# A change to a kernel

A Trainium2 kernel in raw Bass. Each change is traced through the code before it is run; then its result is given, and at the end why.

## The inputs

From the reference program:

~~~python
D_MODEL = 2048
BATCH = 1
SEQ = 512
DEPTH = 1
DEC_BATCH = 8
DEC_SEQ = 8
PAST_LEN = 4096
PAGE_SIZE = 128
CONV_DIM = D_MODEL
CONV_WIDTH = 3
GLA_HEADS = 4
GLA_DK_TOT = D_MODEL // 2
GLA_DV_TOT = D_MODEL
GLA_DK = GLA_DK_TOT // GLA_HEADS
GLA_DV = GLA_DV_TOT // GLA_HEADS
GLA_RANK = 16
GLA_TAU = 16.0
GLA_CHUNK = 64
NORM_EPS = 1e-6
SPLITS = (D_MODEL, D_MODEL, CONV_DIM, CONV_DIM, CONV_DIM, CONV_DIM,
          GLA_DK_TOT, GLA_DK_TOT, GLA_DV_TOT, GLA_DV_TOT, GLA_RANK)
IN_WIDTH = 2 * D_MODEL + 4 * CONV_DIM + 2 * GLA_DK_TOT + 2 * GLA_DV_TOT + GLA_RANK
kernel_name = "hybrid_shortconv_gla_step"
_drawn_inputs = setup_inputs
def setup_inputs(seed: int = 0) -> dict:
    key = jax.random.key(seed)
    ks = jax.random.split(key, 16)
    f32 = jnp.float32
    x_prompt = jax.random.normal(ks[0], (BATCH, SEQ, D_MODEL), f32)
    x_sample = jax.random.normal(ks[1], (DEC_BATCH, DEC_SEQ, D_MODEL), f32)
    state_conv = jax.random.normal(ks[2], (DEPTH, DEC_BATCH, CONV_WIDTH - 1, CONV_DIM), f32)
    state_gla = 0.5 * jax.random.normal(ks[3], (DEPTH, DEC_BATCH, GLA_HEADS, GLA_DK, GLA_DV), f32)
    norm_g = 1.0 + 0.02 * jax.random.normal(ks[4], (DEPTH, D_MODEL), f32)
    w_in = jax.random.normal(ks[5], (DEPTH, D_MODEL, IN_WIDTH), f32) * D_MODEL ** -0.5
    conv_w = jax.random.normal(ks[6], (DEPTH, CONV_WIDTH, CONV_DIM), f32) * CONV_WIDTH ** -0.5
    w_alpha2 = jax.random.normal(ks[7], (DEPTH, GLA_RANK, GLA_DK_TOT), f32) * GLA_RANK ** -0.5
    b_alpha = 0.01 * jax.random.normal(ks[8], (DEPTH, GLA_DK_TOT), f32)
    gla_norm_g = 1.0 + 0.02 * jax.random.normal(ks[9], (DEPTH, GLA_DV), f32)
    w_branch_a = jax.random.normal(ks[10], (DEPTH, CONV_DIM, D_MODEL), f32) * CONV_DIM ** -0.5
    w_branch_b = jax.random.normal(ks[11], (DEPTH, GLA_DV_TOT, D_MODEL), f32) * GLA_DV_TOT ** -0.5
    w_out = jax.random.normal(ks[12], (DEPTH, D_MODEL, D_MODEL), f32) * D_MODEL ** -0.5
    final_norm_g = 1.0 + 0.02 * jax.random.normal(ks[13], (D_MODEL,), f32)
    return {"x_prompt": x_prompt, "x_sample": x_sample, "state_conv": state_conv,
            "state_gla": state_gla, "norm_g": norm_g, "w_in": w_in, "conv_w": conv_w,
            "w_alpha2": w_alpha2, "b_alpha": b_alpha, "gla_norm_g": gla_norm_g,
            "w_branch_a": w_branch_a, "w_branch_b": w_branch_b, "w_out": w_out,
            "final_norm_g": final_norm_g}
def setup_inputs(seed=0):
    import zlib
    import numpy as np
    out = dict(_drawn_inputs(seed))
    spreads = {}
    factors = {'b_alpha': 8.0, 'gla_norm_g': 8.0, 'final_norm_g': 2.773}
    for name, (base, spread) in spreads.items():
        noise = np.random.default_rng([zlib.crc32(name.encode()), seed]).standard_normal(out[name].shape)
        drawn = base * np.exp(spread * noise) if base else spread * noise
        out[name] = __import__('jax').numpy.asarray(drawn.astype(out[name].dtype))
    for name, factor in factors.items():
        out[name] = (out[name] * factor).astype(out[name].dtype)
    return out
~~~

## The kernel

This version passes the check below. Parts that the changes do not touch are left out, as marked.

~~~python
from contextlib import ExitStack
import concourse.bass as bass
from concourse import mybir
ALU = mybir.AluOpType
ACT = mybir.ActivationFunctionType
AX_X = mybir.AxisListType.X
F32 = mybir.dt.float32
F32R = mybir.dt.float32r
U8 = mybir.dt.uint8
P = 128
EPS = 1e-6
TAU = 16.0
# ... lines 13 to 28 left out
NPROD = len(PRODUCTS)
STORED = ("b11", "t3", "b21", "b22", "t1", "t2", "t4")
RING = 3
SOURCE = ("a11", "a21", "a11", "a12", "a21", "a12", "a22")
SLOTS = (("y11", 0, 1, "y21", 2, "y22", 3),
# ... lines 34 to 39 left out
FIRST = [(kind, m) for m in range(8) for kind in ("c", "x", "b", "g")]
FIRST += [("o", m) for m in range(8)]
FIRST += [("ga", m) for m in range(GATE_UNITS // 2, 8)] + [("gb", m) for m in range(8)]
PAIRS_G, PAIRS_B, PAIRS_O = len(FIRST), 8, 8
U_X = 4 * 8
PAIR_A, PAIR_B, PAIR_C = PAIRS_G, PAIRS_G + PAIRS_B, PAIRS_G + 2 * PAIRS_B
NPAIR = PAIR_C + PAIRS_O
# ... lines 47 to 51 left out
        (11, 6, 0, 8))
C_LO = ((2, 0, 3, 7), (4, 1, 0, 7), (5, 0, 7, 8), (6, 1, 7, 8), (7, 2, 7, 8), (8, 3, 0, 8), (9, 4, 7, 8), (10, 5, 0, 8),
        (11, 6, 0, 8))
# ... lines 55 to 60 stand in the diff
                  y_prompt, y_sample, new_conv_prompt, new_gla_prompt, new_conv_sample, new_gla_sample):
    D = x_prompt.shape[2]
    TP = x_prompt.shape[1]
    NS, LS = x_sample.shape[0], x_sample.shape[1]
    TS = NS * LS
    T = TP + TS
# ... lines 67 to 69 left out
    NT = TP // P
# ... lines 71 to 75 left out
    KH = KT // 2
    SCALED_BY_DVE, SCALED_BY_ACT = (3, 0, 1), (4, 2)
    HALF = T // 2
# ... lines 79 to 105 left out
    with ctx:
# ... lines 107 to 109 left out
        ctx.enter_context(nc.sbuf_tensor("arena", [P, arena_bytes // 4], F32))
# ... lines 111 to 124 left out
        HU = KH * P
        def piece(name, at, dt=F32):
            return nc.alloc_sbuf_tensor_at(name, [P, HU], dt, offset=at)
        piece_of = {"a11": [piece("pa11_0", raw_at[1]), piece("pa11_1", hi_at[1] + HU * 4)],
# ... lines 129 to 133 left out
        ring_lo = [piece(f"ring_lo{n}", ring_at[n] + HU * 4, F32R) for n in range(RING)]
# ... lines 135 to 137 left out
        state_3 = nc.alloc_sbuf_tensor_at("state_3", [P, KK, DV], F32, offset=gate_at)
        assert KK * DV <= 2 * T
        conv_state = nc.alloc_sbuf_tensor_at("conv_state", [P, KT, 2 * NS], F32, offset=gate_at)
        mix_at = cursor["at"]
        mix_tile = put("mix_tile", [P, 2, T], F32)
        u_row = nc.alloc_sbuf_tensor_at("u_row", [P, 2, TP + 2], F32, offset=mix_at)
        stat = put("stat", [P, 64], F32)
        eps = put("eps", [P, 1], F32)
        v2_at = cursor["at"]
        v2 = put("v2", [P, 2, DV], F32R)
        q_state = nc.alloc_sbuf_tensor_at("q_state", [P, DV], F32, offset=v2_at)
        nsq = put("nsq", [P, P], F32)
        pair = put("pair", [P, TS], F32)
        e5, v_2, v_3, e1 = (nc.alloc_sbuf_tensor_at(f"part{n}", [P, HALF], F32, offset=v2_at + n * HALF * 4)
                            for n in range(4))
        assert v2_at + 4 * HALF * 4 <= cursor["at"]
        parts = put("parts", [P, (PAIRS_O + 1) * (NT + 1)], F32)
        y_at = cursor["at"]
        act_y = put("act_y", [P, KT, 2, T], F32R)
        y_end = cursor["at"]
        y_f32 = nc.alloc_sbuf_tensor_at("y_f32", [P, KT, 2, T], F32, offset=y_at)
        g_at = cursor["at"]
        act_x = put("act_x", [P, 4, 2, KH, HALF], F32R)
        x_f32 = nc.alloc_sbuf_tensor_at("x_f32", [P, 4, 2, KH, HALF], F32, offset=g_at)
        QUARTER = 2 * KH * HALF * 4
# ... lines 163 to 165 left out
        out_rows = nc.alloc_sbuf_tensor_at("out_rows", [P, PLACES, OUT_N + 2 * P], F32, offset=g_at + 2 * QUARTER)
        back_y = nc.alloc_sbuf_tensor_at("back_y", [P, PLACES, NT + 1, T], F32,
                                         offset=y_at + (KH * 2 * T + HALF) * 4)
        back_x = nc.alloc_sbuf_tensor_at("back_x", [P, AWAY - PLACES, NT + 1, 2 * P], F32,
                                         offset=g_at + 3 * QUARTER)
# ... lines 171 to 227 left out
        acc = [ctx.enter_context(nc.psum_tensor(f"acc{n}", [P, 1024], F32)) for n in range(2)]
        bank = ctx.enter_context(nc.psum_tensor("bank", [P, 4, 512], F32))
# ... lines 230 to 238 left out
        S = {}
# ... lines 240 to 249 left out
        act_self, dve_self, passed = sem("act_self"), sem("dve_self"), sem("passed")
# ... lines 251 to 273 left out
        piece_in = {"a11": [sem(f"a11_in{n}") for n in range(2)], "a22": [sem(f"a22_in{n}") for n in range(2)],
                    "a21": [sem("a21_in")] * 2, "a12": [sem("a12_in")] * 2}
        PER_BUF = {"a11": 2, "a22": 2, "a21": 1, "a12": 1}
        w_sum, part_hi, part_lo, prod_done = (sem(n) for n in ("w_sum", "part_hi", "part_lo", "prod_done"))
# ... lines 278 to 280 left out
        part_saved, c11_read, c12_read, c22_read, c21_act, c21_dve = (
# ... lines 282 to 291 left out
        x_row_in = [sem(f"x_row_in{n}") for n in range(PLACES)]
        out_turned, out_sum, squared, weighted, mean_sq, rms_out = (
            sem(n) for n in ("out_turned", "out_sum", "squared", "weighted", "mean_sq", "rms_out"))
        away_out, back_in = sem("away_out"), sem("back_in")
        y_rstd, y_dve, y_act, y_out_sp, y_out = (
# ... lines 297 to 303 left out
        EARLY, LATE = range(NT - 1, NT + 1), range(0, NT - 1)
# ... lines 305 to 316 left out
        def wait_turn(eng, s, value):
            eng.wait_ge(s, value)
            eng.sem_inc(passed, 1)
        def load_unit(sp, u, src, par):
            if u >= 2:
                wait_turn(sp, lo_ready, u - 1 + START)
            k, c = src.shape[1], src.shape[2]
            sp.dma_start(raw[par][:, :].rearrange("p (k c) -> p k c", k=k), src).then_inc(raw_in[par], 16)
        def round_hi(act, u, par, turns):
# ... lines 326 to 330 left out
            nc.scalar.activation(w_hi[par][:, :], raw[par][:, :], ACT.Copy).then_inc(hi_ready, 1)
# ... lines 332 to 349 left out
        def psum_of(u):
            if u % 2 == 0:
                return [bank[:, n, 0:HALF] for n in range(3)]
            return [bank[:, 3, 0:HALF], acc[0][:, 0:HALF], acc[0][:, 512:512 + HALF]]
# ... lines 354 to 363 left out
        def kind_of(u):
            return FIRST[u][0] if u < PAIR_A else "branch" if u < PAIR_C else "out"
        by_act = [kind_of(u) in ("c", "ga", "gb", "out") for u in range(NPAIR)]
        def c21_done(u):
            if PAIR_A <= u < PAIR_C:
                return mixed[1], u + 1 - PAIR_A
            return (c21_act, sum(by_act[:u + 1])) if by_act[u] else (c21_dve, u + 1 - sum(by_act[:u + 1]))
        closing = [u < PAIR_A and FIRST[u][0] in ("g", "o") for u in range(NPAIR)]
        def closed_before(u):
            return sum(closing[:u])
        def gates_before(u, par):
            return sum(FIRST[v][0] in ("ga", "gb") for v in range(par, u, 2))
# ... lines 376 to 383 stand in the diff
            return slot_of(SLOTS[3][p], 1, True)[:, k, :]
        def way(n):
# ... lines 386 to 396 left out
        def c_split(order, p):
            return 4 + 2 * NPROD + MADE + max(n for n, c in enumerate(order) if c[1] == p) + 1
        def landed(p):
            return 16 * (2 + 2 * (p in AHEAD[0]) + 1 + (p in SPLIT_WAY or p == 1))
        def place(m):
            return (m + 1) % PLACES
        def rows_of(m, tiles, n0=0, n1=2):
            ap = out_rows[:, place(m), 0:OUT_N].rearrange("p (t c) -> p t c", c=2 * P)
            return ap[:, tiles[0]:tiles[-1] + 1, n0 * P:n1 * P]
# ... lines 406 to 415 stand in the diff
        def _(sp):
            sp.dma_start(ident[:, :], const_f32[:, 0:P]).then_inc(ident_in, 16)
            sp.dma_start(g_rows[0:1, :], norm_g[0:1, :]).then_inc(g_in, 16)
            sp.dma_start(x_rows[:, 0, :], x_prompt[0, 0:P, :]).then_inc(x_in[0], 16)
            for t in range(1, NT):
                sp.dma_start(x_rows[:, t, :], x_prompt[0, t * P:(t + 1) * P, :]).then_inc(x_in[t], 16)
                if t == 2:
                    sp.wait_ge(zeroed, 1)
                    sp.dma_start(raw[0][:, :].rearrange("p (k c) -> p k c", k=KT)[:, :, 0:RANK],
                                 w_in_k[:, :, c_lr:c_lr + RANK]).then_inc(raw_in[0], 16)
            sp.dma_start(x_rows[0:TS, NT, :], xs_rows).then_inc(x_in[NT], 16)
# ... lines 427 to 435 left out
            def load_piece(u, name):
                half = (name in ("a12", "a22")) * 1
                c = tiles_of(u)[name in ("a21", "a22")] * P
                if u < PAIR_A:
                    c += {"c": c_cc, "x": c_cx, "b": c_cb, "g": c_cg, "o": c_gg, "ga": c_ga, "gb": c_gb}[FIRST[u][0]]
                    src = w_in_h[half][:, :, c:c + P]
                else:
                    src = (w_a_h, w_b_h, w_o_h)[phase_of(u) - 1][half][:, :, c:c + P]
                sp.dma_start(piece_of[name][u % 2][:, :].rearrange("p (k c) -> p k c", k=KH), src
                             ).then_inc(piece_in[name][u % 2], 16)
            def load_operand(f, p):
                slot = SLOTS[f + 1][p]
                if f == 2:
                    if p in SPLIT_WAY:
                        sp.wait_ge((t3_out, t2_out)[SPLIT_WAY.index(p)], 32 * (PAIRS_B - 1))
                        for b in range(2):
                            sp.dma_start(slot_of(slot, b).bitcast(F32)[:, 0:KH - 1, :],
                                         zp_d[SPLIT_WAY.index(p), b][:, 0:KH - 1, :]).then_inc(blk_in[p], 16)
                    else:
                        for k0, k1 in ((0, KH - 2), (KH - 2, KH - 1)) if p == 1 else ((0, KH - 1),):
                            sp.wait_ge(way_out, 32 * k1)
                            sp.dma_start(slot_of(slot, 1, True)[:, k0:k1, :],
                                         zw_d[WAY[p] - KH // 2][:, k0:k1, :]).then_inc(blk_in[p], 16)
                elif p in AHEAD[f]:
                    for b in range(2):
                        sp.dma_start(slot_of(slot, b).bitcast(F32), zs_d[f, AHEAD[f].index(p), b]).then_inc(blk_in[p], 16)
                else:
                    sp.dma_start(slot_of(slot, 1, True),
                                 zt_d[f, STORED.index(PRODUCTS[p].split()[1])]).then_inc(blk_in[p], 16)
            def load_operands(u, p0, p1):
                for p in range(p0, p1):
                    sp.wait_ge(prod_done, NPROD * (u - 1) + p)
                    load_operand(phase_of(u) - 1, p)
            for u in range(NPAIR):
                if u + 1 in (PAIR_A, PAIR_B):
                    sp.wait_ge(ahead_out, 32 * aheads(phase_of(u)))
                    load_operand(phase_of(u), 0)
                if u == 0:
                    sp.wait_ge(lo_ready, U_O - 1 + START)
                elif u == 1:
                    sp.wait_ge(half_done, NH - 2)
                else:
                    sp.wait_ge(part_lo, NPROD * (u - 2) + 6)
                load_piece(u, "a11")
                if u == 1:
                    sp.wait_ge(lo_ready, U_O + START)
                elif u > 1:
                    sp.wait_ge(part_lo, NPROD * (u - 2) + 7)
# ... lines 484 to 486 left out
                if u == PAIR_C:
                    load_operands(u, 1, 2)
                if u - 1 in (PAIR_A, PAIR_B, PAIR_C):
                    load_operands(u - 1, 4, NPROD)
                if u == 0:
                    sp.wait_ge(half_done, NH - 2)
                else:
                    sp.wait_ge(part_lo, NPROD * (u - 1) + 5)
                load_piece(u, "a21")
                if u == 0:
                    sp.wait_ge(lo_ready, U_O + START)
                else:
                    sp.wait_ge(part_lo, NPROD * (u - 1) + 6)
                load_piece(u, "a12")
# ... lines 501 to 508 stand in the diff
            nc.gpsimd.memset(raw[0][:, :], 0.0).then_inc(zeroed, 1)
            pool.dma_start(vec_rows[cbal:cbal + 8, :], b_alpha[0].rearrange("(k p) -> k p", p=P)).then_inc(const_in, 16)
# ... lines 511 to 534 left out
            def load_state(i, j):
                rows = state_gla[0, j, i, :, :].rearrange("(k p) v -> k p v", p=P)
                if NS * i + j >= SLOTS_S:
                    pool.wait_ge(st_out[j % SLOTS_S], KK * 16 * (NS // SLOTS_S * i + j // SLOTS_S))
                for kk in range(KK):
                    pool.dma_start(state_of(j)[:, kk, :], rows[kk]).then_inc(st_in[j // 2 % 2], 16)
# ... lines 541 to 544 left out
            for h in range(NH):
# ... lines 546 to 554 left out
                if i is not None:
                    rows = new_gla_sample[0, j, i, :, :].rearrange("(k p) v -> k p v", p=P)
                    for kk in range(KK):
                        pool.wait_ge(seq_upd, (i * NS + j) * KK + kk + 1)
                        pool.dma_start(rows[kk], state_of(j)[:, kk, :]).then_inc(st_out[j % SLOTS_S], 16)
# ... lines 560 to 601 left out
            def store_tails(r):
                pool.wait_ge(tail_saved, r + 1)
                for b in range(4):
                    c = (r * 4 + b % 2 * 2 + b // 2 * KH) * P
                    rows = tail_rows[b]
# ... lines 607 to 655 left out
            for m in range(PAIRS_B):
# ... lines 657 to 663 left out
                if m == 0:
                    pool.wait_ge(prod_done, NPROD * PAIR_A)
# ... lines 666 to 677 left out
            for m in range(PAIRS_B - 1):
# ... lines 679 to 681 left out
                pool.wait_ge(c11_read, PAIR_B + m + 1)
# ... lines 683 to 702 left out
            def load_rows(m):
                cols = slice(m * 2 * P, (m + 1) * 2 * P)
                at = rows_of(m, range(NT + 1))
                for dst, src in ((at[:, 0:NT, :], x_prompt[0].rearrange("(t p) c -> p t c", p=P)[:, :, cols]),
                                 (at[0:S0, NT, :], x_prompt[0, LAST:TP, cols]), (at[S0:P, NT, :], xs_rows[:, cols]),
                                 (out_rows[:, place(m), OUT_N:], final_norm_g[cols].partition_broadcast(P))):
                    pool.dma_start(dst, src).then_inc(x_row_in[place(m)], 16)
            for m in range(PAIRS_O):
                pool.wait_ge(prod_done, NPROD * (PAIR_C + m - 1) + (3 if m else NPROD + 5))
                if m >= PLACES:
                    pool.wait_ge(away_out, 16 * (m - PLACES + 1))
                load_rows(m)
                if 2 <= m < AWAY + 2:
                    pool.wait_ge(weighted, m - 1)
                    pool.dma_start(rows_d[m - 2], out_rows[:, place(m - 2), 0:OUT_N]).then_inc(away_out, 16)
            pool.wait_ge(away_out, 16 * AWAY)
            pool.wait_ge(prod_done, NPROD * (NPAIR - 1) + 1)
            for m in range(PLACES):
                pool.dma_start(back_y[:, m, :, 0:2 * P], rows_d[m].rearrange("p (t c) -> p t c", c=2 * P)
                               ).then_inc(back_in, 16)
            pool.wait_ge(prod_done, NPROD * (NPAIR - 1) + 2)
            for m in range(PLACES, AWAY):
# ... lines 725 to 732 stand in the diff
        def block_of(c):
            return c if c < PAIRED else PAIRED + NT - 1 - c
        def half_parts(j):
# ... lines 736 to 767 left out
        def _(act):
            A = nc.scalar.activation
            def row_squares(t):
# ... lines 771 to 774 left out
                A(w_lo[1][0:n, :], x_rows[0:n, t, :], ACT.Square,
                  accum_out=stat[0:n, t:t + 1]).then_inc(sq_done, 1)
# ... lines 777 to 790 left out
            for t in range(NT + 1):
# ... lines 792 to 798 left out
                for g in range(KT // G4):
                    act.wait_ge(xt_done, t * (KT // G4) + g + 1)
                    A(act_y[:, g * G4:(g + 1) * G4, 0, t * P:t * P + n],
                      acc[g // 2][:, g % 2 * 512:g % 2 * 512 + G4 * n].rearrange("p (k t) -> p k t", k=G4),
                      ACT.Copy).then_inc(h_hi, 1)
            act.wait_ge(code_done, 1)
# ... lines 805 to 812 stand in the diff
                    act.wait_ge(w_sum, sums_before(g))
                if g >= RING:
                    act.wait_ge(prod_done, g - RING + 1)
                A(ring_hi[g % RING][:, :], piece_of[src][u % 2][:, :], ACT.Copy).then_inc(part_hi, 1)
            def save_half(v):
# ... lines 818 to 820 left out
                src = half_bank[v % 2][:, 0:HALF]
                if i == H:
# ... lines 823 to 827 left out
                    A(mix_tile[:, 1, cols], src, ACT.Sigmoid).then_inc(half_saved, 1)
# ... lines 829 to 846 left out
            def chunk_outputs(i, c):
# ... lines 848 to 858 left out
                A(o_c[:, c % 2, :, :], ap, ACT.Copy).then_inc(chunk_sq, 1)
# ... lines 860 to 865 left out
            def save_kd(i, n):
# ... lines 867 to 869 left out
                A(kd_rows[:, 2 * n:2 * n + 2, :], b_out, ACT.Copy).then_inc(kd_saved, 1)
            def save_keys(i):
# ... lines 872 to 874 left out
                A(kd_seq[:, :, :], b_keys.rearrange("p (g d) -> p g d", g=2), ACT.Copy).then_inc(key_hi, 1)
# ... lines 876 to 921 left out
            def decays(i):
# ... lines 923 to 929 left out
                A(qe[:, :, :], cum[:, :, :], ACT.Exp, scale=1 / TAU).then_inc(eb_ready, 1)
            for h in range(NH):
# ... lines 932 to 943 left out
                if i is not None:
                    act.wait_ge(seq_mm, i * NS + NS)
                    A(q_state[:, :], b_smp, ACT.Copy).then_inc(inter_saved, 1)
# ... lines 947 to 967 left out
                if i is not None:
                    act.wait_ge(kd_diff, i + 1)
                    A(mix_tile[:, :, :], mix_tile[:, :, :], ACT.Exp, scale=-1 / TAU).then_inc(kd_exp, 1)
# ... lines 971 to 978 left out
                if h - NH in (-6, -5, -2, -1):
                    q = {-6: 0, -5: 1, -2: 2, -1: 3}[h - NH]
                    act.wait_ge(x_raw, q + 1)
                    A(act_x[:, q, 1, :, :], x_f32[:, q, 0, :, :], ACT.Copy).then_inc(x_hi, 1)
            act.wait_ge(half_done, NH)
# ... lines 984 to 990 stand in the diff
                if c is None:
                    act.wait_ge(prod_done, NPROD * u + NPROD)
                    A(dst, psum_of(u)[1], ACT.Sigmoid, scale=-1.0).then_inc(c21_act, 1)
                else:
                    act.wait_ge(c, u + 1)
                    A(dst, dst, ACT.Sigmoid, scale=-1.0 if n else 1.0).then_inc(act_self, 1)
            def sigmoid(u, k, n, src):
# ... lines 998 to 1000 left out
                else:
                    act.wait_ge(prod_done, NPROD * u + NPROD)
                if 4 * z + k >= 2:
                    act.wait_ge(sig_read, 4 * z + k - 1)
                A(sig[:, k % 2, :], src, ACT.Sigmoid, scale=-1.0 if n else 1.0).then_inc(sig_set, 1)
# ... lines 1006 to 1012 left out
            def slice_hi(u, p):
                m = u - PAIR_B
                act.wait_ge(c_made, 2 * m + (1 if p == 4 else 2))
                A(high_at(p), made_at(m, p), ACT.Copy).then_inc(t_hi, 1)
            def rest_hi(n):
                _, p, k0, k1 = C_HI[n]
                src = slot_of(SLOTS[3][p], 1, True)[:, k0:k1, :]
                if p == 0 and k1 < KH:
                    act.wait_ge(c11_read, PAIR_C - 1)
                    act.wait_ge(way_out, 32 * (PAIRS_B - 1))
                    act.wait_ge(t_lo, 2 * (PAIRS_B - 1))
                elif p == 0:
                    act.wait_ge(first_sum, 1)
                    src = e1[:, :].rearrange("p (k t) -> p k t", k=1)
# ... lines 1027 to 1030 left out
                A(slot_of(SLOTS[3][p], 0)[:, k0:k1, :], src, ACT.Copy).then_inc(x_hi, 1)
            def squares(m, tiles, n0, n1, group, count):
                act.wait_ge(squared, count)
                junk = mix[(PAIR_C + min(m, PAIRS_O - 2)) % 2][:, :, :].rearrange("p a t -> p (a t)")
                w = (n1 - n0) * P
                for t in tiles:
                    dst = junk[:, t * 2 * P:t * 2 * P + w] if t < NT else square_b[:, 0:w]
                    ins = A(dst, rows_of(m, [t], n0, n1)[:, 0, :], ACT.Square,
                            accum_out=parts[:, group * (NT + 1) + t:group * (NT + 1) + t + 1])
                ins.then_inc(squared, 1)
            def save_c21(u):
                act.wait_ge(prod_done, NPROD * u + NPROD)
                act.wait_ge(c11_read, u + 1)
                A(mix[u % 2][:, 1, 0:HALF], psum_of(u)[1], ACT.Copy, scale=-1.0).then_inc(c21_act, 1)
            for u in range(NPAIR):
                kind = kind_of(u)
                last = kind_of(u - 1) if u else "branch"
                for p in range(NPROD):
                    g = u * NPROD + p
                    if p == 1:
                        if u:
                            act.wait_ge(c11_read, u)
# ... lines 1053 to 1057 left out
                            act.wait_ge(c22_read, u)
                        save(u, 2, e5, 1)
                    if p == 3:
# ... lines 1061 to 1067 stand in the diff
                    if p == 0 and last == "c":
                        act.wait_ge(prod_done, NPROD * u)
                        A(c_tile[1][:, 0, :], psum_of(u - 1)[1], ACT.Copy).then_inc(c21_act, 1)
                    if g + 2 < NG:
                        split_hi(g + 2)
                    if kind in ("ga", "gb") and p == 5:
                        gate(u, 0, 0, c11_read)
# ... lines 1075 to 1088 left out
                    for h, start in ((1, PAIR_A), (2, PAIR_B)):
                        q = SPLITS[h - 1].get(g - (start - 1) * NPROD)
                        if q is not None:
                            slot = SLOTS[h][0 if q in AHEAD[h - 1] else q]
                            if q in AHEAD[h - 1]:
                                act.wait_ge(ahead_in, 16 * (aheads(h - 2) + AHEAD[h - 1].index(q) + 1))
                            else:
                                act.wait_ge(blk_in[q], 16 * (h + sum(q in AHEAD[n] for n in range(h - 1))))
                            A(slot_of(slot, 0), slot_of(slot, 1, True), ACT.Copy).then_inc(x_hi, 1)
                    m = u - PAIR_B
                    if 0 <= m < MADE and p == 5:
                        act.wait_ge(c11_read, u + 1)
                        A(slot_of(SLOTS[3][0], 0)[:, m, :], made_at(m, 0), ACT.Copy).then_inc(x_hi, 1)
# ... lines 1102 to 1104 left out
                        slice_hi(u - 1, 2)
                    for n, c in enumerate(C_HI):
                        if g - (PAIR_C - 1) * NPROD == c[0]:
# ... lines 1108 to 1114 stand in the diff
                act.wait_ge(mean_sq, count)
                A(stat[:, 16 + tiles[0]:16 + tiles[-1] + 1], stat[:, 8 + tiles[0]:8 + tiles[-1] + 1], ACT.Sqrt
                  ).then_inc(rms_out, 1)
            def scale_row(t, count):
                act.wait_ge(y_rstd, count)
                act.wait_ge(weighted, PAIRS_O - 1 + count)
# ... lines 1121 to 1138 stand in the diff
        def _(pe):
            pe.wait_ge(ident_in, 16)
            def forget_code(t):
                n = P if t < NT else TS
                out = bank[:, 2 + t // 2, t % 2 * 256:t % 2 * 256 + 2 * n] if t < NT else bank[:, 0, 0:2 * n]
# ... lines 1144 to 1147 left out
            def stay_warm(n):
                for _ in range(n):
                    nc.tensor.transpose(bank[:, 0, 0:P], ident[:, :], ident[:, :])
# ... lines 1151 to 1387 left out
            def turn_out(u, n):
                m = u - PAIR_C
                if n == 0:
                    pe.wait_ge(c11_read, u + 1)
                    pe.wait_ge(*c12_done(u))
                else:
                    pe.wait_ge(c22_read, u + 1)
                    pe.wait_ge(*c21_done(u))
                if 2 * m + n:
                    pe.wait_ge(out_sum, 2 * m + n)
                for c in range(NT + 1):
                    tr = turned(u, n, c, acc[1][:, c * P:(c + 1) * P])
                tr.then_inc(out_turned, 1)
            def turn_early():
                pe.wait_ge(c22_read, NPAIR)
                pe.wait_ge(*c12_done(NPAIR - 1))
                pe.wait_ge(out_sum, 2 * (PAIRS_O - 1))
                for n in range(2):
                    for c in EARLY:
# ... lines 1407 to 1412 stand in the diff
            def turn_late():
                pe.wait_ge(c11_read, NPAIR - 1)
                pe.wait_ge(*c21_done(NPAIR - 1))
                for c in LATE:
                    tr = turned(NPAIR - 1, 1, c, bank[:, 0, c * P:(c + 1) * P])
                tr.then_inc(out_turned, 1)
# ... lines 1419 to 1426 stand in the diff
                    if u == 0 and p in (1, 2, 4, 6):
                        fresh = (1, 2, 4, 6).index(p) + 1
# ... lines 1429 to 1432 left out
                    if u == PAIR_C:
                        fresh = c_split(C_HI, p)
                        if p in SPLIT_WAY:
                            pe.wait_ge(blk_in[p], landed(p))
                    if fresh:
# ... lines 1438 to 1445 stand in the diff
                        pe.wait_ge(*c12_done(u - 2))
                    if p == 3 and u >= 2:
                        pe.wait_ge(c11_read, u - 1)
# ... lines 1449 to 1451 left out
                    r = g % RING
                    late = u in (0, PAIR_A, PAIR_B, PAIR_C)
                    if not late:
                        pe.wait_ge(part_lo, g + 1)
                    order = [(n, k) for n in range(3) for k in range(KH)]
# ... lines 1457 to 1464 stand in the diff
                        if late and k == 0 and n == 2 and fresh:
                            pe.wait_ge(x_lo, fresh)
                        mm = nc.tensor.matmul(out, (ring_hi, ring_lo)[a][r][:, k * P:(k + 1) * P],
# ... lines 1468 to 1471 left out
                    mm.then_inc(prod_done, 1)
            turn_late()
        @block.vector
        def _(dve):
# ... lines 1476 to 1479 left out
            count = [0]
            base = [0]
            def link(ins):
                count[0] += 1
                ins.then_inc(dve_self, 1)
                dve.wait_ge(dve_self, base[0] + count[0])
# ... lines 1486 to 1554 left out
            def split_w2(i):
                dve.wait_ge(w2_in, 64 * (i + 1))
                if i:
                    dve.wait_ge(logits, i)
                link(V.tensor_copy(w2_r[:, :], w2_rows[:, :]))
                V.tensor_tensor(w2_r[high, :], w2_rows[high, :], w2_r[high, :].bitcast(F32), ALU.subtract
# ... lines 1561 to 1572 stand in the diff
                    dve.wait_ge(piece_in["a22"][u % 2], 16 * (u // 2 + 1))
# ... lines 1574 to 1586 stand in the diff
            def h_diff(q, a, b, step):
                low, high = x_f32[:, q, 0, :, :], x_f32[:, q, 1, :, :]
                if step == 0:
# ... lines 1590 to 1592 left out
                if step == 2:
                    link(V.tensor_tensor(low, low, high, ALU.add))
# ... lines 1595 to 1636 left out
            def level_merge(i, l):
# ... lines 1638 to 1646 left out
                for c in range(NT):
                    turned = c >= PAIRED
                    dst, m = queries(scores[:, c * P:(c + 1) * P], l, turned), queries(masks[:, l, :], l, turned)
                    src = b_gram[:, c * P:(c + 1) * P]
                    if l < len(LEVELS):
                        a = c % PAIRED * P
                        src = queries(b_gram[:, a:a + P], l, turned)
# ... lines 1654 to 1856 left out
            def quarter(tile, n, j):
                return tile[:, n, j * HALF:(j + 1) * HALF]
# ... lines 1859 to 1865 stand in the diff
                        5: (0, 1, b3, v_2[:, :], c12_read)}[p]
            def gates(u, p):
# ... lines 1868 to 1870 left out
                if p == 3:
                    before = gates_before(u, u % 2)
                    if before:
                        dve.wait_ge(gate_out[u % 2], 16 * before)
# ... lines 1875 to 1877 left out
                V.tensor_tensor(quarter(mix[u % 2], n, j), a, b, ALU.add).then_inc(read, 1)
            def conv_c(u, p):
# ... lines 1880 to 1883 left out
                V.tensor_tensor(c_tile[n][:, j, :], a, b, ALU.add).then_inc(read, 1)
            def samples(t):
                return t.rearrange("p (s l) -> p s l", s=NS)
            def conv_x(u, p):
                parts_ready(u, p)
                if p == 6:
                    dve.wait_ge(c21_act, sum(by_act[:u]))
# ... lines 1891 to 2009 left out
            def branch_b(u, p):
# ... lines 2011 to 2020 left out
                if p == 3:
# ... lines 2022 to 2025 left out
                    V.tensor_tensor(b11, quarter(mix_tile, 0, 0), e1[:, :], ALU.add
                                    ).then_inc(first_sum if m == PAIRS_B - 1 else c11_read, 1)
                if p == 4:
# ... lines 2029 to 2034 left out
                    V.tensor_tensor(b22, quarter(mix_tile, 1, 1), v_3[:, :], ALU.add).then_inc(c22_read, 1)
                if p == 5:
                    dve.wait_ge(prod_done, NPROD * u + 6)
                    link(V.tensor_tensor(v_2[:, :], b3, v_2[:, :], ALU.add))
                    link(V.tensor_tensor(v_2[:, :], v_2[:, :], quarter(gate_tile, 0, 1), ALU.mult))
                    V.tensor_tensor(b12, b12, v_2[:, :], ALU.add).then_inc(mixed[0], 1)
# ... lines 2041 to 2044 left out
                    else:
                        dve.wait_ge(c11_read, u + 1)
                    link(V.tensor_tensor(t1, b11, b12, ALU.subtract))
                    if m == PAIRS_B - 1:
                        dve.wait_ge(x_hi, c_split(C_HI, 0))
                        dve.wait_ge(x_lo, c_split(C_LO, 0))
                        dve.sem_inc(c11_read, 1)
# ... lines 2052 to 2054 left out
                if p == 6:
                    g = quarter(gate_tile, 1, 0)
                    dve.wait_ge(prod_done, NPROD * u + 7)
                    dve.wait_ge(c_made, 2 * m + 1)
                    link(V.scalar_tensor_tensor(out=g, in0=b2, scalar=-1.0, in1=g, op0=ALU.mult, op1=ALU.mult))
                    V.tensor_tensor(b21, quarter(mix_tile, 1, 0), g, ALU.add).then_inc(mixed[1], 1)
# ... lines 2061 to 2072 left out
            def rest_lo(n):
                _, p, k0, k1 = C_LO[n]
                slot = SLOTS[3][p]
                src = slot_of(slot, 1, True)[:, k0:k1, :]
                if p == 0 and k1 == KH:
                    src = e1[:, :].rearrange("p (k t) -> p k t", k=1)
                dve.wait_ge(x_hi, 4 + 2 * NPROD + MADE + [c[1:] for c in C_HI].index(C_LO[n][1:]) + 1)
                V.tensor_tensor(slot_of(slot, 1)[:, k0:k1, :], src, slot_of(slot, 0)[:, k0:k1, :].bitcast(F32),
                                ALU.subtract).then_inc(x_lo, 1)
            def out_pair(u, p):
                if p == 6:
                    return
# ... lines 2085 to 2091 stand in the diff
                if n:
                    V.scalar_tensor_tensor(out=dst, in0=a, scalar=-1.0, in1=b, op0=ALU.mult, op1=ALU.subtract
                                           ).then_inc(read, 1)
                else:
                    V.tensor_tensor(dst, a, b, ALU.add).then_inc(read, 1)
            def add_rows(m, n):
                if n == 0:
                    dve.wait_ge(x_row_in[place(m)], 64 * (m // PLACES + 1))
                dve.wait_ge(out_turned, 2 * m + n + 1)
# ... lines 2101 to 2106 stand in the diff
                g = out_rows[:, place(m), OUT_N:].rearrange("p (o c) -> p o c", o=1).to_broadcast([P, len(tiles), 2 * P])
                V.tensor_tensor(dst, dst, g, ALU.mult).then_inc(weighted, 1)
            first = {"c": conv_c, "x": conv_x, "b": conv_b, "g": close_add, "o": close_add, "ga": gates, "gb": gates}
            dve.wait_ge(half_saved, NH)
            V.memset(u_row[:, :, 0:2], 0.0)
            for u in range(NPAIR):
                kind = kind_of(u)
# ... lines 2114 to 2124 stand in the diff
                    if g == 0:
                        dve.wait_ge(x_hi, 4)
                        x_low(3)
# ... lines 2128 to 2159 left out
                    for n, c in enumerate(C_LO):
                        if g - (PAIR_C - 1) * NPROD == c[0]:
                            rest_lo(n)
# ... lines 2163 to 2176 stand in the diff
                dve.wait_ge(squared, count)
                sums = parts[:, 0:groups * (NT + 1)].rearrange("p (m t) -> p t m", t=NT + 1)
                link(V.tensor_reduce(of_tiles(0, tiles), sums[:, tiles[0]:tiles[-1] + 1, :], AX_X, ALU.add))
                V.tensor_scalar(of_tiles(8, tiles), of_tiles(0, tiles), 1.0 / D, EPS, ALU.mult, ALU.add
                                ).then_inc(mean_sq, 1)
            def roots(tiles, count):
                dve.wait_ge(rms_out, count)
                refined(of_tiles(16, tiles), of_tiles(8, tiles), None, of_tiles(24, tiles), of_tiles(32, tiles))
                dve.sem_inc(y_rstd, 1)
# ... lines 2186 to 2205 stand in the diff
_INS = ["x_prompt", "x_sample", "state_conv", "state_gla", "norm_g", "w_in", "conv_w", "w_alpha2", "b_alpha",
        "gla_norm_g", "w_branch_a", "w_branch_b", "w_out", "final_norm_g"]
def _constants(tp, ns, ls):
# ... lines 2209 to 2213 left out
    rows = t - (P - ns * ls)
    sel = (rows[:, None] // ls == np.arange(ns)[None, :]) & (rows[:, None] >= 0)
# ... lines 2216 to 2245 left out
~~~

## The check

Each version is built for the chip and then run in the instruction-level simulator with its race detector on. The run must end, and the outputs must be finite and agree with the reference within bounds. A version can fail by a data race, a semaphore race, a deadlock, NaN or inf, wrong values, a read of memory that it has not written, or a refusal by the build. The simulator fills memory that was never written with NaN and refuses most reads of bytes that still belong to an earlier tile. The race detector takes semaphore waits and drains, with what follows from them, as order. Queue order serves between TensorE's matmuls and transposes, except in the row-tile case below; on another engine it does not order a compute instruction's write after an earlier compute instruction's read, whatever the distance. It also counts as data races, when nothing orders them, two engines on one PSUM bank and 32-partition quadrant, reads included; two matmuls from different row tiles of one tiling mode into one bank and quadrant; and two Pool instructions in which different Q7 cores both read or both write the same 16 partitions, the cores being counted from each operand's start partition. A wait on an engine's compute instruction covers its earlier compute instructions. Most reads of SBUF or PSUM bytes last written under another tensor's name are refused, padding included.

## Change 1, to the kernel above

~~~diff
--- before.py
+++ after.py
@@ -55,6 +55,7 @@
 PLACES, AWAY = 3, 5
 SLOTS_S = 4
 NG = NPAIR * NPROD
+LAST_ORDER = (0, 1, 2, 4, 5, 3, 6)
 def hybrid_kernel(nc, x_prompt, x_sample, state_conv, state_gla, norm_g, w_in, conv_w, w_alpha2,
                   b_alpha, gla_norm_g, w_branch_a, w_branch_b, w_out, final_norm_g,
                   const_f32,
@@ -376,8 +377,14 @@
         def z_tile(u):
             kind, m = FIRST[u]
             return mix[(m + 1) % 2] if kind == "o" else gate_tile
+        def product_at(g):
+            return LAST_ORDER[g % NPROD] if g >= NG - NPROD else g % NPROD
+        def end_of(u, p):
+            return NPROD * u + (LAST_ORDER.index(p) if u == NPAIR - 1 else p) + 1
+        def source_of(g):
+            return "a11" if g >= NG - NPROD and product_at(g) == 5 else SOURCE[product_at(g)]
         def sums_before(g):
-            return 4 * (g // NPROD) + (0, 1, 2, 2, 3, 4, 4)[g % NPROD]
+            return 4 * (g // NPROD) + (0, 1, 2, 2, 3, 4, 4)[product_at(g)]
         mix = [gate_tile, mix_tile]
         GATES_A = 16 * (PAIRS_B + 1)
         def raw_slice(p, k):
@@ -406,10 +413,11 @@
         def parts_of_row(t):
             return ((0, back_y[:, :, t, 0:2 * P]), (PLACES * 2 * P, back_x[:, :, t, :]),
                     (AWAY * 2 * P, out_rows[:, :, t * 2 * P:(t + 1) * 2 * P]))
-        def store_rows(eng, t, done):
+        def store_rows(eng, t, scaled, before, done):
             r0 = S0 if t == NT else 0
             to = ys_rows if t == NT else y_prompt[0, t * P:(t + 1) * P, :]
-            for c, part in parts_of_row(t):
+            for n, (c, part) in enumerate(parts_of_row(t)):
+                eng.wait_ge(scaled, 3 * before + n + 1)
                 w = part.shape[1] * 2 * P
                 eng.dma_start(to[:, c:c + w].rearrange("t (q c) -> t q c", c=2 * P), part[r0:P]).then_inc(done, 16)
         @block.sync
@@ -501,8 +509,7 @@
                 if u in (PAIR_A, PAIR_B, PAIR_C):
                     load_operands(u, 2 if u == PAIR_C else 3, 4)
             for t in SCALED_BY_DVE:
-                sp.wait_ge(y_dve, SCALED_BY_DVE.index(t) + 1)
-                store_rows(sp, t, y_out_sp)
+                store_rows(sp, t, y_dve, SCALED_BY_DVE.index(t), y_out_sp)
             sp.wait_ge(y_out_sp, 16 * 3 * len(SCALED_BY_DVE))
         @block.gpsimd
         def _(pool):
@@ -725,8 +732,7 @@
                 pool.dma_start(back_x[:, m - PLACES, :, :], rows_d[m].rearrange("p (t c) -> p t c", c=2 * P)
                                ).then_inc(back_in, 16)
             for t in SCALED_BY_ACT:
-                pool.wait_ge(y_act, SCALED_BY_ACT.index(t) + 1)
-                store_rows(pool, t, y_out)
+                store_rows(pool, t, y_act, SCALED_BY_ACT.index(t), y_out)
             pool.wait_ge(y_out, 16 * 3 * len(SCALED_BY_ACT))
         MID = TP // 2
         PAIRED = NT // 2
@@ -805,8 +811,8 @@
             A(lr_t[:, 0:TP].rearrange("p (c t) -> p c t", c=NT), lr_parts(0)[0], ACT.Copy)
             A(lr_t[:, TP:T], lr_parts(0)[1], ACT.Copy).then_inc(lr_saved, 1)
             def split_hi(g):
-                u, p = g // NPROD, g % NPROD
-                src = SOURCE[p]
+                u, p = g // NPROD, product_at(g)
+                src = source_of(g)
                 if p in (0, 3, 6):
                     act.wait_ge(piece_in[src][u % 2], 16 * (u // PER_BUF[src] + 1))
                 else:
@@ -984,7 +990,7 @@
             split_hi(1)
             save_half(NH - 1)
             def save(u, b, dst, p):
-                act.wait_ge(prod_done, NPROD * u + p + 1)
+                act.wait_ge(prod_done, end_of(u, p))
                 A(dst[:, :], psum_of(u)[b], ACT.Copy).then_inc(part_saved, 1)
             def gate(u, n, j, c):
                 dst = mix[u % 2][:, n, j * HALF:(j + 1) * HALF]
@@ -1061,7 +1067,7 @@
                         if u:
                             act.wait_ge(*c12_done(u - 1))
                         save(u, 1, v_2, 2)
-                    if p == 5:
+                    if p == (5 if u < NPAIR - 1 else 4):
                         save(u, 1, v_3, 4)
                     if p == 0 and last == "out":
                         save_c21(u - 1)
@@ -1108,7 +1114,7 @@
                             rest_hi(n)
                     if u == PAIR_C and p == 2:
                         A(stat[:, 40:41], eps[:, :], ACT.Sqrt)
-                    if u > PAIR_C and p == 5:
+                    if u > PAIR_C and p == (5 if u < NPAIR - 1 else 4):
                         act.wait_ge(out_sum, 2 * (u - PAIR_C))
                         squares(u - 1 - PAIR_C, range(NT + 1), 0, 2, u - 1 - PAIR_C, u - 1 - PAIR_C)
             def root_out(tiles, count):
@@ -1121,18 +1127,14 @@
                 if count == 1:
                     act.wait_ge(back_in, 16 * AWAY)
                 for _, part in parts_of_row(t):
-                    ins = A(part, part, ACT.Copy, scale=stat[:, 24 + t:25 + t])
-                ins.then_inc(y_act, 1)
+                    A(part, part, ACT.Copy, scale=stat[:, 24 + t:25 + t]).then_inc(y_act, 1)
             L = PAIRS_O - 1
             act.wait_ge(out_sum, 2 * L + 1)
             squares(L, EARLY, 0, 2, L, L)
-            save_c21(NPAIR - 1)
             root_out(EARLY, 1)
+            scale_row(SCALED_BY_ACT[0], 1)
             act.wait_ge(out_sum, 2 * L + 2)
             squares(L, LATE, 0, 1, L, L + 1)
-            act.wait_ge(out_sum, 2 * L + 3)
-            squares(L, LATE, 1, 2, L + 1, L + 2)
-            scale_row(SCALED_BY_ACT[0], 1)
             root_out(LATE, 2)
             scale_row(SCALED_BY_ACT[1], 2)
         @block.tensor
@@ -1407,6 +1409,8 @@
                         o = (2 * EARLY.index(c) + n) * P
                         tr = turned(NPAIR - 1, n, c, acc[1][:, o:o + P])
                 tr.then_inc(out_turned, 1)
+            def turn_first_late():
+                pe.wait_ge(c11_read, NPAIR)
                 for c in LATE:
                     tr = turned(NPAIR - 1, 0, c, acc[1][:, (4 + c) * P:(5 + c) * P])
                 tr.then_inc(out_turned, 1)
@@ -1419,8 +1423,8 @@
             for u in range(NPAIR):
                 f = phase_of(u)
                 b1, b2, b3 = psum_of(u)
-                for p in range(NPROD):
-                    g = u * NPROD + p
+                for g in range(u * NPROD, (u + 1) * NPROD):
+                    p = product_at(g)
                     slot = SLOTS[f][p]
                     out = (b2, b3, b2, b1, b2, b3, b2)[p]
                     fresh = 0
@@ -1438,8 +1442,8 @@
                         pe.wait_ge(x_hi, fresh)
                     if p == 0 and u < U_X and u % 16 == 15:
                         turn_tails(u // 16)
-                    if u > PAIR_C and p in (1, 3):
-                        turn_out(u - 1, p // 2)
+                    if u > PAIR_C and g % NPROD in (1, 3):
+                        turn_out(u - 1, g % NPROD // 2)
                     if p == 0 and u >= 2:
                         pe.wait_ge(*c21_done(u - 2))
                     if p == 1 and u >= 2:
@@ -1457,8 +1461,10 @@
                     if not late:
                         order = [(n, k) for k in range(KH) for n in range(3)]
                     for n, k in order:
-                        if g == NG - 1 and (n, k) == (0, 2):
+                        if g == NG - 2 and (n, k) == (0, 3):
                             turn_early()
+                        if g == NG - 1 and (n, k) == (0, 4):
+                            turn_first_late()
                         a, b = ((0, 0), (1, 0), (0, 1))[n] if late else PASSES[n]
                         if late and k == 0 and n == 1:
                             pe.wait_ge(part_lo, g + 1)
@@ -1561,12 +1567,12 @@
                                 ).then_inc(w2_split, 1)
             split_w2(0)
             def split_lo(g):
-                u, p = g // NPROD, g % NPROD
+                u = g // NPROD
                 dve.wait_ge(part_hi, g + 1)
-                V.tensor_tensor(ring_lo[g % RING][:, :], piece_of[SOURCE[p]][u % 2][:, :],
+                V.tensor_tensor(ring_lo[g % RING][:, :], piece_of[source_of(g)][u % 2][:, :],
                                 ring_hi[g % RING][:, :].bitcast(F32), ALU.subtract).then_inc(part_lo, 1)
             def add_pieces(g):
-                u, p = g // NPROD, g % NPROD
+                u, p = g // NPROD, product_at(g)
                 a11, a21, a12, a22 = (piece_of[name][u % 2][:, :] for name in ("a11", "a21", "a12", "a22"))
                 if p == 1:
                     dve.wait_ge(piece_in["a21"][0], 16 * (u + 1))
@@ -1574,13 +1580,16 @@
                     ins = V.tensor_tensor(a21, a21, a22, ALU.add)
                 else:
                     dve.wait_ge(w_sum, sums_before(g) - 1)
-                    dve.wait_ge(part_lo, u * NPROD + {2: 1, 4: 2, 5: 4}[p])
+                    dve.wait_ge(part_lo, u * NPROD + {2: 1, 4: 2, 5: 4 if u < NPAIR - 1 else 3}[p])
                 if p == 2:
                     ins = V.tensor_tensor(a11, a11, a21, ALU.add)
                 if p == 4:
                     ins = V.tensor_tensor(a21, a11, a22, ALU.subtract)
-                if p == 5:
+                if p == 5 and u < NPAIR - 1:
                     ins = V.tensor_tensor(a12, a12, a11, ALU.add)
+                if p == 5 and u == NPAIR - 1:
+                    dve.wait_ge(piece_in["a12"][0], 16 * (u + 1))
+                    ins = V.tensor_tensor(a11, a12, a11, ALU.add)
                 ins.then_inc(w_sum, 1)
             def h_of(kh, j, b):
                 return act_y[:, kh * KH:(kh + 1) * KH, b, j * HALF:(j + 1) * HALF].bitcast(F32)
@@ -1859,7 +1868,7 @@
             def parts_ready(u, p):
                 dve.wait_ge(part_saved, 4 * u + {3: 1, 4: 4, 5: 3, 6: 4}[p])
                 if p != 4:
-                    dve.wait_ge(prod_done, NPROD * u + p + 1)
+                    dve.wait_ge(prod_done, end_of(u, p))
             def terms(u, p):
                 b1, b2, b3 = psum_of(u)
                 return {3: (0, 0, b1, e1[:, :], c11_read), 4: (1, 1, v_3[:, :], e5[:, :], c22_read),
@@ -2085,7 +2094,7 @@
                 m = u - PAIR_C
                 n, j, a, b, read = terms(u, p)
                 dst = quarter(mix[u % 2], n, j)
-                if p == 3 and m >= 2:
+                if p == (3 if u < NPAIR - 1 else 4) and m >= 2:
                     dve.wait_ge(out_turned, 2 * m - 2)
                     dve.wait_ge(squared, m - 1)
                 parts_ready(u, p)
@@ -2101,6 +2110,12 @@
                 dst = rows_of(m, range(NT + 1), n, n + 1)
                 V.tensor_tensor(dst, dst, acc[1][:, 0:(NT + 1) * P].rearrange("p (t c) -> p t c", c=P), ALU.add
                                 ).then_inc(out_sum, 1)
+            L = PAIRS_O - 1
+            def add_last(tiles, n0, n1, src, count):
+                dve.wait_ge(out_turned, count)
+                dst = rows_of(L, tiles, n0, n1)
+                return V.tensor_tensor(dst, dst, src.rearrange("p (t c) -> p t c", t=len(tiles)), ALU.add
+                                       ).then_inc(out_sum, 1)
             def weight(m, tiles, count):
                 dve.wait_ge(squared, count)
                 dst = rows_of(m, tiles)
@@ -2114,11 +2129,11 @@
                 last = kind_of(u - 1) if u else "branch"
                 for p in range(NPROD):
                     g = u * NPROD + p
-                    v, q = (u, p - 1) if p else (u - 1, NPROD - 1)
+                    v, q = (u, product_at(g - 1)) if p else (u - 1, NPROD - 1)
                     if g and q >= 3:
                         stage = (branch_a, branch_b, out_pair)[phase_of(v) - 1] if v >= PAIR_A else first[FIRST[v][0]]
                         stage(v, q)
-                    if (g + 3) % NPROD in (1, 2, 4, 5) and g and g + 3 < NG:
+                    if g and g + 3 < NG and product_at(g + 3) in (1, 2, 4, 5):
                         add_pieces(g + 3)
                     if g + 2 < NG:
                         split_lo(g + 2)
@@ -2163,14 +2178,11 @@
                     m = u - 1 - PAIR_C
                     if m >= 0 and p in (1, 3):
                         add_rows(m, p // 2)
-                    if m >= 0 and p == 6:
+                    if u == NPAIR - 1 and p == 5:
+                        dve.wait_ge(x_row_in[place(L)], 64 * (L // PLACES + 1))
+                        add_last(EARLY, 0, 2, acc[1][:, 0:4 * P], 2 * L + 1)
+                    if m >= 0 and p == (6 if u < NPAIR - 1 else 5):
                         weight(m, range(NT + 1), m + 1)
-            L = PAIRS_O - 1
-            def add_last(tiles, n0, n1, src, count):
-                dve.wait_ge(out_turned, count)
-                dst = rows_of(L, tiles, n0, n1)
-                V.tensor_tensor(dst, dst, src.rearrange("p (t c) -> p t c", t=len(tiles)), ALU.add
-                                ).then_inc(out_sum, 1)
             def of_tiles(at, tiles):
                 return stat[:, at + tiles[0]:at + tiles[-1] + 1]
             def means(tiles, groups, count):
@@ -2186,20 +2198,29 @@
             def scale_row(t, count):
                 dve.wait_ge(weighted, L + count)
                 for _, part in parts_of_row(t):
-                    ins = V.tensor_scalar(part, part, stat[:, 24 + t:25 + t], None, ALU.mult)
-                ins.then_inc(y_dve, 1)
-            out_pair(NPAIR - 1, NPROD - 1)
-            dve.wait_ge(x_row_in[place(L)], 64 * (L // PLACES + 1))
-            add_last(EARLY, 0, 2, acc[1][:, 0:4 * P], 2 * L + 1)
-            add_last(LATE, 0, 1, acc[1][:, 4 * P:7 * P], 2 * L + 2)
+                    V.tensor_scalar(part, part, stat[:, 24 + t:25 + t], None, ALU.mult).then_inc(y_dve, 1)
+            def last_c21():
+                dve.wait_ge(prod_done, NG)
+                V.tensor_scalar(quarter(mix[(NPAIR - 1) % 2], 1, 0), psum_of(NPAIR - 1)[1], -1.0, None, ALU.mult
+                                ).then_inc(c21_act, 1)
+            def last_squares():
+                rows = rows_of(L, LATE, 1, 2)
+                junk = mix[(NPAIR - 2) % 2][:, 1, 0:len(LATE) * P].rearrange("p (t c) -> p t c", c=P)
+                dve.wait_ge(out_sum, 2 * L + 3)
+                link(V.tensor_tensor(junk, rows, rows, ALU.mult))
+                g = (L + 1) * (NT + 1) + LATE[0]
+                link(V.tensor_reduce(parts[:, g:g + len(LATE)], junk, AX_X, ALU.add))
             means(EARLY, PAIRS_O, L + 1)
             weight(L, EARLY, L + 1)
-            add_last(LATE, 1, 2, bank[:, 0, 0:3 * P], 2 * L + 3)
             roots(EARLY, 1)
             dve.wait_ge(back_in, 16 * AWAY)
+            add_last(LATE, 0, 1, acc[1][:, 4 * P:7 * P], 2 * L + 2)
             scale_row(SCALED_BY_DVE[0], 1)
-            means(LATE, PAIRS_O + 1, L + 3)
-            weight(L, LATE, L + 3)
+            last_c21()
+            add_last(LATE, 1, 2, bank[:, 0, 0:3 * P], 2 * L + 3)
+            last_squares()
+            means(LATE, PAIRS_O + 1, L + 2)
+            weight(L, LATE, L + 2)
             roots(LATE, 2)
             for t in SCALED_BY_DVE[1:]:
                 scale_row(t, 2)
~~~

### Trace

1. Hunks in order.
   - `LAST_ORDER` is new.
   - `product_at`, `end_of` and `source_of` are new, and `sums_before` is re-keyed.
   - `store_rows` waits per part. The SP and Pool callers follow on `y_dve` and `y_act`.
   - `split_hi` and `save` use the new maps. `v_3` is saved, and the squares are taken, at loop index 4 of the last pair.
   - In the ACT tail, `save_c21(NPAIR - 1)` and the second LATE `squares` go, and a scale moves up.
   - On PE, `turn_early` is split off `turn_first_late`, and the product loop is reordered.
   - DVE `split_lo`, `add_pieces` and `parts_ready` are re-keyed, and the mix wait moves to p 4.
   - `add_last` for EARLY moves into the loop. `last_c21` and `last_squares` are new on DVE and touch `mix`, `parts` and `c21_act`.
   - The final counts become L + 2.

2. Weight pieces in the last pair. The positions hold p = 0, 1, 2, 4, 5, 3, 6. Is a11 still needed when `V.tensor_tensor(a11, a12, a11, ALU.add)` overwrites it? The readers are p2's split, and `a11 - a22` for p4. The DVE waits for `part_lo` u*7+3 (position 2 split) and for `w_sum` 4u+3 (p4's sum complete). `part_lo` follows `part_hi`, so ACT's read is covered as well. a12 is read after `piece_in["a12"][0]` reaches 16*(u+1). p3 then splits the untouched a12. ACT waits for `w_sum` 4u+3 for p4 and 4u+4 for p5, which matches the order of the sums. The algebra holds.

3. Progress of that stage. The p4 sum is issued at DVE loop 0 and waits for `part_lo` u*7+2, which was split one iteration earlier. The p5 sum at loop 1 waits for u*7+3, split at loop 0. Neither blocks.

4. Saves and block results. `part_saved` keeps the order e1, e5, v_2, v_3. v_3 waits for `end_of(u,4)` = 7u+4. DVE loop 4 runs `out_pair(u,4)`, loop 5 p5 (prod_done 7u+5), and loop 6 p3 (7u+6). The first of these to write `mix` is p4, and it holds the waits `out_turned` 12 and `squared` 6 (m = 7). Those cover the transposes of pair 5 and the junk of `squares(5)`. PE's reuse waits for b2 and b3 are partly in lines left out.

5. Does PE lock with DVE? `turn_early`, inside position 5, needs `c22_read` NPAIR (DVE loop 4), c12 (loop 5) and `out_sum` 14 (loop 3). DVE loop 5 then waits for `out_turned` 2*7+1 = 15, which is turn 15. `turn_first_late`, in position 6, needs `c11_read` NPAIR from DVE loop 6, whose product is position 5. The split for position 6 was issued at DVE loop 4. `weight(6)` at loop 5 needs `squared` 7, which ACT gives at its index 4 after `out_sum` 14. Everything advances.

6. PSUM. EARLY turns fill `acc[1]` columns 0:512, one bank, and the first LATE turns fill 512:896, the next bank. `add_rows(6,1)` read both, and `out_sum` 14 covers that. DVE may read the first bank while PE writes the second, so there is no shared bank. `turn_late` uses bank 0 after `c11_read` NPAIR-1 and c21. The PSUM page's collision rule is respected there.

7. `last_c21` on DVE increments `c21_act`, which ACT otherwise increments. Could an older wait be met by it? It follows `prod_done` NG, and PE passed its c21 waits for pairs up to NPAIR-2 before finishing those products. The final wait needs every increment. The operand is one PSUM tensor with fp32 out to SBUF, which is legal. The lost `c11_read` wait is replaced by DVE's own waits of step 4.

8. Store waits. Each row gives three increments, and `3 * before + n + 1` counts 1..3 for the first row and 4..6 for the second. Each is an increment on the scaling engine's own instruction for that part, so the part is finished.

9. `last_squares` scratch. It uses `mix[(NPAIR - 2) % 2][:, 1, 0:len(LATE) * P]`. With TP = 512 and TS = 64, T = 576, NT = 4 and LATE = 0, 1, 2. The flat columns are 576..960 of the [P, 2, 576] tile. Who else writes there? ACT's `squares` picks `mix[(PAIR_C + min(m, PAIRS_O - 2)) % 2]`. For m = 7 that is PAIR_C + 6 = NPAIR - 2, the same tile.
   - EARLY, t = 3: columns 768..1024, counted as `squared` 8. DVE waited for it in `means(EARLY, PAIRS_O, L + 1)`, so this part is ordered.
   - LATE, w = 128: t = 0 gives 0..128, t = 1 gives 256..384, and t = 2 gives 512..640. The last overlaps 576..640 of DVE's scratch. Its increment brings `squared` to 9.

10. Is `squared` 9 or anything after it waited for before DVE's multiply? DVE's waits after `means(EARLY)`, apart from those on its own `dve_self`, are:
    - `squared` 8 in weight;
    - `rms_out` 1 and `back_in`;
    - `out_turned` 16, `weighted` and `prod_done` NG;
    - `out_turned` 17 and `out_sum` 17.

    `rms_out` 1 comes from `root_out(EARLY, 1)`, which ACT issues before the LATE squares. `out_turned` 17 comes from PE after `c11_read` and `c21_act`. The last `c21_act` increment is now DVE's own, and the earlier ones predate ACT's tail. No path carries ACT's LATE squares. The wait for 9 is in `means(LATE, PAIRS_O + 1, L + 2)`, after `last_squares`.

11. The reverse direction. ACT's LATE squares wait for `out_sum` 2L+2 = 16 and `squared` 8. DVE raises `out_sum` to 16 before its multiply, so that does not order ACT after DVE's reduce. Both engines write columns 576..640, and DVE's `tensor_reduce` reads them, with nothing between. ACT also has `scale_row(SCALED_BY_ACT[0], 1)` in front of these squares, which brings the two closer in time.

12. The `parts` columns do not meet. ACT writes group 7 and DVE writes group 8, at (L+1)*5 = 40..42. Both fit in 9*5 = 45.

13. Weighing. The pipeline reordering, semaphore counts and PSUM use hold on the printed lines. The scratch overlap between ACT's third LATE square and DVE's product is unordered on every schedule, so the race detector is expected to report it. Wrong sums would be only a timing-dependent consequence. The forecast is a data race in the SBUF mix tile.

Verdict before the run: it fails with a data race (chance of passing: 4 in 100).

### Result

The version failed with a data race.

~~~text
RaceCondition: Single-core race (core 0)
WRITE(gate_tile_68) without proper synchronization with prior op WRITE(gate_tile_68) which is Activation instruction #1533, but this WRITE is only synchronized with Activation instructions through #1527.
Prior Instruction I-5640 : ACT Activation out=[dt.float32@gate_tile_68_set+512:[[1152, 128], [1, 128]], dt.float32@parts_83_set+37:[[45, 128], [1, 1]]] in=[dt.float32@out_rows_88_set+3584:[[4608, 128], [1, 128]], 0, 1, 0] func=ActivationFunctionType.Square  update:S[squared]++1
Current Instruction I-31000 : DVE TensorTensor wait:S[out_sum]>=17 out=[dt.float32@gate_tile_68_set+576:[[1152, 128], [1, 384]]] in=[dt.float32@out_rows_88_set+3200:[[4608, 128], [256, 3], [1, 128]], dt.float32@out_rows_88_set+3200:[[4608, 128], [256, 3], [1, 128]]] op=AluOpType.mult  update:S[dve_self]++1
~~~

## Trying a fix

Steps 9 to 11 found it. Activation's #1533 is the t = 2 LATE square, columns 512 to 639 of `gate_tile`; the DVE multiply writes 576 to 959 after `out_sum` 17, synchronized only through #1527. A repair must order them or, keeping the overlap, separate their bytes.

~~~diff
--- before.py
+++ after.py
@@ -2206,5 +2206,5 @@
             def last_squares():
                 rows = rows_of(L, LATE, 1, 2)
-                junk = mix[(NPAIR - 2) % 2][:, 1, 0:len(LATE) * P].rearrange("p (t c) -> p t c", c=P)
+                junk = mix[(NPAIR - 2) % 2][:, 1, TS:TS + len(LATE) * P].rearrange("p (t c) -> p t c", c=P)
                 dve.wait_ge(out_sum, 2 * L + 3)
                 link(V.tensor_tensor(junk, rows, rows, ALU.mult))
~~~

With `TS` = 64 the scratch becomes flat columns 640 to 1023 of 1152. ACT's LATE squares end at 639, and its EARLY square on 768 to 1023 is covered by `squared` 8, which `means(EARLY, PAIRS_O, L + 1)` waits for; the squares of row block 6 came before that. Counts and values stay the same. The remaining risk is a later fault in the reordered tail, or in a left-out line, that this race hid. The printed counts for `weighted`, `c21_act` and the stores hold. Chance of passing: 89 in 100.

The patched version passed the check.

The run confirms that the unordered overlap is gone and that the rest of the changed tail passes the checker. The patched version was not run on a chip. The patch cures the fault by placement alone: it adds no wait and gives up neither an overlap of the engines nor a part of the change. The printed tail shows no second place with the same slip.

## Why change 1 failed

The deciding rule is the check's: accesses of two engines to the same bytes, at least one of them a write, need an order that follows from semaphore waits or drains. The overview page of the Trainium skill likewise calls unsynced concurrent access to the same memory a real hazard. Before the change ACT took both LATE squares itself, so this scratch had one engine at that point.

On a chip ACT could overwrite DVE's squares before `tensor_reduce` reads them, giving a wrong mean square; whether the timing does so is not shown by any run.

The trace in hindsight. The forecast was right, with the right cause. Steps 9 and 10 decided it, and step 11 adds the reverse direction, with the `tensor_reduce` that reads the shared columns.

The deciding steps 9 to 11 hold. Step 4 left PE's reuse waits partly to left-out lines. The patched version keeps the reordered products, the split turns, `last_c21` and the per-part stores. The checker therefore accepts them together on this run, which tests none of them alone. The trace named no separate second fault, and none showed.

To carry over. When work that used a shared scratch tile moves to another engine, compute the flat column ranges that each engine still reads or writes there. Where two ranges meet and at least one access is a write, find the waits or drains that order the two accesses; a wait that the new engine makes only after its write does not put that write after the other engine's access.
